# A change to a kernel

A Trainium2 kernel in Tile. Each change is traced through the code before it is run; then its result is given, and at the end why.

## The inputs

From the reference program:

~~~python
D_MODEL = 2048
BATCH = 1
SEQ = 256
DEPTH = 2
N_A_LAYERS = DEPTH // 2
N_B_LAYERS = DEPTH - N_A_LAYERS
CHUNK = 128
A_EXPAND = 2
A_WIDTH = A_EXPAND * D_MODEL
A_GROUPS = 8
A_GROUP_DIM = A_WIDTH // A_GROUPS
B_HEADS = 16
B_HEAD_DIM = D_MODEL // B_HEADS
B_WIDTH = B_HEADS * B_HEAD_DIM
Q_BLOCK = 128
DN_ALPHA = (2.0 * DEPTH) ** 0.25
DN_BETA = (8.0 * DEPTH) ** -0.25
LN_EPS = 1e-5
kernel_name = "yoco_gmlp_stickbreaking_deepnorm"
_drawn_inputs = setup_inputs
def setup_inputs(seed: int = 0) -> dict:
    key = jax.random.key(seed)
    ks = jax.random.split(key, 16)
    f32 = jnp.float32
    x = jax.random.normal(ks[0], (BATCH, SEQ, D_MODEL), f32)
    a_w_in = jax.random.normal(ks[1], (N_A_LAYERS, D_MODEL, 3 * A_WIDTH), f32) * D_MODEL ** -0.5
    a_b_in = 0.02 * jax.random.normal(ks[2], (N_A_LAYERS, 3 * A_WIDTH), f32)
    a_vln_g = 1.0 + 0.02 * jax.random.normal(ks[3], (N_A_LAYERS, A_WIDTH), f32)
    a_vln_b = 0.02 * jax.random.normal(ks[4], (N_A_LAYERS, A_WIDTH), f32)
    a_w_s = jax.random.normal(ks[5], (N_A_LAYERS, A_GROUPS, CHUNK, CHUNK), f32) * CHUNK ** -0.5
    a_b_s = 1.0 + 0.02 * jax.random.normal(ks[6], (N_A_LAYERS, A_GROUPS, CHUNK), f32)
    a_w_out = jax.random.normal(ks[7], (N_A_LAYERS, A_WIDTH, D_MODEL), f32) * (A_WIDTH ** -0.5 * DN_BETA)
    kv_w = jax.random.normal(ks[8], (D_MODEL, 2 * B_WIDTH), f32) * D_MODEL ** -0.5
    b_w_in = jax.random.normal(ks[9], (N_B_LAYERS, D_MODEL, 2 * B_WIDTH), f32) * D_MODEL ** -0.5
    b_w_out = jax.random.normal(ks[10], (N_B_LAYERS, B_WIDTH, D_MODEL), f32) * (B_WIDTH ** -0.5 * DN_BETA)
    ln_g = 1.0 + 0.02 * jax.random.normal(ks[11], (DEPTH, D_MODEL), f32)
    ln_b = 0.02 * jax.random.normal(ks[12], (DEPTH, D_MODEL), f32)
    return {"x": x, "a_w_in": a_w_in, "a_b_in": a_b_in, "a_vln_g": a_vln_g, "a_vln_b": a_vln_b,
            "a_w_s": a_w_s, "a_b_s": a_b_s, "a_w_out": a_w_out, "kv_w": kv_w,
            "b_w_in": b_w_in, "b_w_out": b_w_out, "ln_g": ln_g, "ln_b": ln_b}
def setup_inputs(seed=0):
    import zlib
    import numpy as np
    out = dict(_drawn_inputs(seed))
    spreads = {}
    factors = {'a_b_in': 8.0, 'a_vln_g': 8.0, 'a_vln_b': 8.0, 'a_b_s': 8.0}
    for name, (base, spread) in spreads.items():
        noise = np.random.default_rng([zlib.crc32(name.encode()), seed]).standard_normal(out[name].shape)
        drawn = base * np.exp(spread * noise) if base else spread * noise
        out[name] = __import__('jax').numpy.asarray(drawn.astype(out[name].dtype))
    for name, factor in factors.items():
        out[name] = (out[name] * factor).astype(out[name].dtype)
    return out
~~~

## The kernel

This version passes the check below.

~~~python
from contextlib import ExitStack
from itertools import zip_longest
import concourse.bass as bass
import concourse.tile as tile
from concourse import mybir
from concourse.masks import make_identity
from concourse._compat import with_exitstack
F32 = mybir.dt.float32
F32R = mybir.dt.float32r
AF = mybir.ActivationFunctionType
ALU = mybir.AluOpType
PSUM = bass.MemoryType.PSUM
P = 128
D = 2048
S = 256
NTOK = S // P
AW = 4096
G = 8
NT = 512
KD = D // P
KA = AW // P
HEADS = 16
HPT = NT // P
ALPHA = 4.0 ** 0.25
EPS = 1e-5
SCALE = float(P) ** -0.5
CK = 2
WB = 5
HPINS = {6: (0, 1)}
TAIL = 7
HEAD = 7
ACT_M = (1, 3)
PINS = {4: (0, 1), 5: (2, 3)}
WARM = 5
NP = 2
def plan(nk, hooks={}):
    each = (nk - 2 * NP) // CK
    steps = ["P1", "Q5", "P2", 1, "P6", 1, "U3", "P7", 1, 1, "Q3"] + [1] * (each - 4) + [0, "Q4"] + [0] * (each - 1)
    return [x for i, s in enumerate(steps) for x in [s, *hooks.get(i, ())]]
@with_exitstack
def trunk_kernel(ctx, tc, x, xT, w_in, b_in, vln_g, vln_b, w_sT, b_sT, w_out, kv_w, bw_in, bw_out, ln_g, ln_b, ln_gT, ln_bT, out):
    nc = tc.nc
    const = ctx.enter_context(tc.tile_pool(name="const", bufs=1))
    lead = ctx.enter_context(tc.tile_pool(name="lead", bufs=1))
    wraw = ctx.enter_context(tc.tile_pool(name="wraw", bufs=6))
    wspl = ctx.enter_context(tc.tile_pool(name="wspl", bufs=WB))
    big = ctx.enter_context(tc.tile_pool(name="big", bufs=25))
    bcp = ctx.enter_context(tc.tile_pool(name="bcp", bufs=3))
    small = ctx.enter_context(tc.tile_pool(name="small", bufs=2))
    ps_acc = ctx.enter_context(tc.tile_pool(name="ps_acc", bufs=4, space=PSUM))
    ps_aux = ctx.enter_context(tc.tile_pool(name="ps_aux", bufs=4, space=PSUM))
    uid = [0]
    def nm(s):
        uid[0] += 1
        return f"{s}_{uid[0]}"
    def big_tile(shape, dt, s):
        return big.tile(shape, dt, tag="big", name=nm(s))
    def aux(s):
        return ps_aux.tile([P, NT], F32, tag="aux", name=nm(s))
    def acc_bank(s):
        return ps_acc.tile([P, NT], F32, tag="acc", name=nm(s))
    last_w = []
    def bcast(row, q=nc.gpsimd, after=None):
        t = bcp.tile([P, NT], F32, tag="bc", name=nm("bc"))
        d = q.dma_start(t, row.partition_broadcast(P))
        if after:
            order(after, d)
        return t
    def split(hi, lo, src):
        h = nc.scalar.copy(hi, src)
        return h, nc.vector.tensor_tensor(out=lo, in0=src, in1=hi.bitcast(F32), op=ALU.subtract)
    def order(*ins):
        for a, b in zip(ins, ins[1:]):
            tc.add_manual_dep(b.ins, a.ins.name,
                              mybir.DependencyInfo(mybir.DependencyClass.NoSync, mybir.DependencyReason.DATA),
                              reason="issue order")
    def mm3(acc, ah, al, bh, bl, start, stop, **kw):
        first = nc.tensor.matmul(acc, lhsT=ah, rhs=bh, start=start, stop=False, **kw)
        nc.tensor.matmul(acc, lhsT=ah, rhs=bl, start=False, stop=False, **kw)
        nc.tensor.matmul(acc, lhsT=al, rhs=bh, start=False, stop=stop, **kw)
        return first
    lead.tile([P, P // 8], F32, name="pad")
    xTh = lead.tile([P, KD, S], F32R, name="xTh")
    xTl = lead.tile([P, KD, S], F32R, name="xTl")
    ident = lead.tile([P, P], F32, name="ident")
    ntri = lead.tile([P, P], F32R, name="ntri")
    nones = lead.tile([P, P], F32R, name="nones")
    make_identity(nc, ident)
    zrow = big_tile([P, 512], F32, "zrow")
    nc.vector.memset(zrow, 0.0)
    eps_t = const.tile([P, 1], F32, name="eps_t")
    nc.vector.memset(eps_t, EPS)
    lut = small.tile([P, 1], F32, tag="lut", name="lut", bufs=1)
    nc.scalar.activation(lut, eps_t, AF.Gelu_apprx_tanh)
    wz = big_tile([P, 512], F32R, "wz")
    nc.vector.tensor_copy(wz, zrow)
    warm = aux("warm")
    for i in range(WARM):
        nc.tensor.matmul(warm[:, 0:512], lhsT=wz[:, 0:P], rhs=wz, start=(i == 0), stop=(i == WARM - 1))
    def load_chunk(wv, c, col0, spill=False, ahead=None):
        r = wraw.tile([P, CK, NT], F32, tag="raw", name=nm("raw"))
        src = wv[:, c * CK : (c + 1) * CK, col0 : col0 + NT]
        if not ahead:
            last_w[:] = [nc.sync.dma_start(r, src)]
        if spill:
            wh, wl = big_tile([P, CK, NT], F32R, "wh"), big_tile([P, CK, NT], F32R, "wl")
        else:
            wh = wspl.tile([P, CK, NT], F32R, tag="wh", name=nm("wh"))
            wl = wspl.tile([P, CK, NT], F32R, tag="wl", name=nm("wl"))
        if ahead:
            steps = []
            for j in range(CK):
                x_split = ahead(j - CK)
                nc.sync.dma_start(r[:, j, :], src[:, j, :])
                steps += [split(wh[:, j, :], wl[:, j, :], r[:, j, :]), x_split]
            for engine in zip(*steps):
                order(*engine)
        else:
            split(wh, wl, r)
        return wh, wl
    def gemm(w, col0, nk, stat, evac, tail=0, head=0, ahead=None, halves=False, cuts=1, after=None):
        w_ = NT // cuts
        accs = [ps_acc.tile([P, w_ if tok else NT], F32, tag="acc", name=nm("acc")) for tok in range(NTOK)]
        wv = w.rearrange("(k p) n -> p k n", p=P)
        nch = nk // CK
        wh, wl = [None] * nch, [None] * nch
        def load(c):
            halve = halves and c == 0
            if ahead and not halve:
                ahead(c)
            wh[c], wl[c] = load_chunk(wv, c, col0, spill=nch - tail <= c < nch - WB or c < head - WB, ahead=ahead if halve else None)
        full = [(slice(0, NT), accs[0])], [(slice(0, w_), accs[1])]
        for i in range(1, cuts):
            full[1].append((slice(i * w_, (i + 1) * w_), ps_aux.tile([P, w_], F32, tag="aux", name=nm("acc"))))
        def use(c, toks, pieces=full):
            first = None
            for j in range(CK):
                k = c * CK + j
                sh, sl = stat(k)
                for tok in toks:
                    ts = slice(tok * P, (tok + 1) * P)
                    for cs, acc in pieces[tok]:
                        m = mm3(acc, sh[:, ts], sl[:, ts], wh[c][:, j, cs], wl[c][:, j, cs],
                                start=(k == 0), stop=(k == nk - 1))
                        first = first or m
            return first
        both = list(range(NTOK))
        for c in range(head):
            if c < head - WB:
                load(c)
            else:
                with tc.issue_after(after[0][0] if c < 6 else after[1][0]):
                    load(c)
            first = use(c, [0])
            for m in HPINS.get(c, ()):
                order(after[1][1][m], first)
        for c in range(head):
            use(c, [1])
        for c in range(head, nch - tail):
            load(c)
            use(c, both)
        for c in range(nch - tail, nch):
            load(c)
            use(c, [0])
        if tail:
            pins = evac(0, accs[0]) or {}
            for cs, acc in full[1]:
                for c in range(nch - tail, nch):
                    first = use(c, [1], (None, [(cs, acc)]))
                    for t in pins.get(c - (nch - tail), ()):
                        order(t, first)
                evac(1, acc, cs)
        else:
            for tok in both:
                evac(tok, accs[tok])
    kw = dict(skip_group_check=True)
    def a_forms(h, l, p):
        raw = big_tile([P, 2 * p, S], F32, "ar")
        nc.vector.tensor_tensor(out=raw, in0=h.bitcast(F32), in1=l.bitcast(F32), op=ALU.add)
        a11, a21, a12, a22 = [raw[:, k * p : (k + 1) * p, t * P : (t + 1) * P] for k in range(2) for t in range(2)]
        f = big_tile([P, 4, p, P], F32, "af")
        fh, fl = big_tile([P, 4, p, P], F32R, "afh"), big_tile([P, 4, p, P], F32R, "afl")
        for i, (a, b, op) in enumerate([(a21, a22, ALU.subtract), (f[:, 0], a11, ALU.subtract),
                                        (a11, a21, ALU.subtract), (a12, f[:, 1], ALU.add)]):
            nc.vector.tensor_tensor(out=f[:, i], in0=a, in1=b, op=op)
        split(fh, fl, f)
        return fh, fl
    def block(w, cols, nk, stat, forms, p, plan, snap, final):
        wv = w.rearrange("(k p) n -> p k n", p=P)
        b = [None] * 4
        def bank(i):
            if b[i] is None:
                b[i] = (aux if i in (1, 2) else acc_bank)("acc")
                return b[i], True
            return b[i], False
        def load(k, half):
            r = wraw.tile([P, CK, NT], F32, tag="raw", name=nm("raw"))
            nc.sync.dma_start(r[:, 0:p, :], wv[:, k : k + p, cols[half] : cols[half] + NT])
            return r[:, 0:p, :]
        def add(dst, src):
            nc.vector.tensor_tensor(out=dst, in0=dst, in1=src, op=ALU.add)
        raw = {}
        def product(i, src, a):
            wh = wspl.tile([P, CK, NT], F32R, tag="wh", name=nm("wh"))
            wl = wspl.tile([P, CK, NT], F32R, tag="wl", name=nm("wl"))
            split(wh[:, 0:p, :], wl[:, 0:p, :], src)
            acc, new = bank(i)
            for j in range(p):
                ah, al = a(j)
                mm3(acc, ah, al, wh[:, j, :], wl[:, j, :], new and j == 0, j == p - 1, **kw)
            return acc
        def quarter(k0, tok):
            def a(j):
                return tuple(t[:, tok * P : (tok + 1) * P] for t in stat(k0 + j))
            return a
        def form(i):
            return lambda j: (forms[0][:, i, j, :], forms[1][:, i, j, :])
        def P1():
            raw["x"], raw["y"], raw["z"] = load(0, 0), load(0, 1), load(p, 1)
            snap("P1", product(1, raw["x"], quarter(0, 0)))
            add(raw["x"], raw["y"])
        def Q5():
            snap("Q5", product(2, raw["x"], form(0)))
            add(raw["x"], raw["z"])
        def U3():
            add(raw["y"], raw["z"])
        def P2():
            raw["w"] = load(p, 0)
            product(0, raw["w"], quarter(p, 0))
        def P6():
            snap("P6", product(1, raw["x"], form(1)))
            add(raw["x"], raw["w"])
        def P7():
            snap("P7", product(1, raw["y"], form(2)))
        def Q3():
            product(2, raw["z"], form(3))
        def Q4():
            product(1, raw["x"], quarter(p, 1))
        steps = dict(P1=P1, Q5=Q5, P2=P2, P6=P6, U3=U3, P7=P7, Q3=Q3, Q4=Q4)
        left = {h: [2 * p + c * CK for c in range((nk - 2 * p) // CK)] for h in (0, 1)}
        def use(half, k0, wh, wl, toks):
            first = None
            for j in range(CK):
                k = k0 + j
                sh, sl = stat(k)
                for tok in toks:
                    ts = slice(tok * P, (tok + 1) * P)
                    acc, new = bank(2 * half + tok)
                    m = mm3(acc, sh[:, ts], sl[:, ts], wh[:, j, :], wl[:, j, :], new, k == nk - 1, **kw)
                    first = first or m
            return first
        for s in plan:
            if callable(s) or isinstance(s, str):
                steps.get(s, s)()
                continue
            k = left[s].pop(0)
            wh, wl = load_chunk(wv, k // CK, cols[s])
            use(s, k, wh, wl, (1, 0) if s else (0, 1))
            if not left[s]:
                for tok in range(NTOK):
                    final(tok, s, b[2 * s + tok])
    snapped = []
    def bias_block(w, cols, nk, stat, forms, p, plan, dst, then):
        def snap(name, acc):
            d = dst(*dict(P1=(0, 0), Q5=(1, 1), P6=(0, 1), P7=(1, 1))[name])
            snapped[:] = [nc.vector.tensor_tensor(out=d, in0=d, in1=acc, op=ALU.add if name in ("P1", "Q5") else ALU.subtract)]
        def final(tok, half, acc):
            d = dst(tok, half)
            nc.vector.tensor_tensor(out=d, in0=d, in1=acc, op=ALU.add)
            then(tok, half)
        block(w, cols, nk, stat, forms, p, plan, snap, final)
    def rsqrt_var(mv, s, fill=None):
        ve = small.tile([P, 1], F32, tag="ve", name=nm("ve"))
        nc.vector.tensor_scalar(out=ve, in0=mv[:, 1:2], scalar1=EPS, scalar2=None, op0=ALU.add)
        sd = small.tile([P, 1], F32, tag="sd", name=nm("sd"))
        nc.scalar.activation(sd, ve, AF.Sqrt)
        y0 = small.tile([P, 1], F32, tag="y0", name=nm("y0"))
        fillers = fill() if fill else []
        chain = [nc.vector.reciprocal(y0, sd)]
        t = small.tile([P, 1], F32, tag="nt", name=nm("nt"))
        chain.append(nc.vector.tensor_scalar(out=t, in0=y0, scalar1=y0, scalar2=ve, op0=ALU.mult, op1=ALU.mult))
        t2 = small.tile([P, 1], F32, tag="nt2", name=nm("nt2"))
        chain.append(nc.vector.tensor_scalar(out=t2, in0=t, scalar1=-0.5, scalar2=1.5, op0=ALU.mult, op1=ALU.add))
        y1 = small.tile([P, 1], F32, tag="y1", name=nm(s))
        chain.append(nc.vector.tensor_tensor(out=y1, in0=y0, in1=t2, op=ALU.mult))
        order(*[i for pair in zip_longest(fillers, chain) for i in pair if i is not None])
        return y1, chain[-1]
    def aggregate(stats, s, fill=None):
        mv = small.tile([P, 2], F32, tag="mv", name=nm("mv"))
        nc.vector.bn_aggr(mv, stats)
        return mv, *rsqrt_var(mv, s, fill and (lambda: fill(mv)))
    def ln_apply(dst, src, mv, rstd, g, b):
        nc.vector.scalar_tensor_tensor(out=dst, in0=src, scalar=mv[:, 0:1], in1=g, op0=ALU.subtract, op1=ALU.mult)
        nc.vector.scalar_tensor_tensor(out=dst, in0=dst, scalar=rstd, in1=b, op0=ALU.mult, op1=ALU.add)
    xTv = xT.rearrange("(k p) t -> p k t", p=P)
    def load_xT(a, b, q):
        xr = big_tile([P, b - a, S], F32, "xTr")
        q.dma_start(xr, xTv[:, a:b, :])
        for i in range(a, b, 2):
            e = min(i + 2, b)
            done = split(xTh[:, i:e, :], xTl[:, i:e, :], xr[:, i - a : e - a, :])
        return done
    def xstat(k):
        return xTh[:, k, :], xTl[:, k, :]
    def x_ahead(c):
        if c < 0:
            return load_xT(c + CK, c + CK + 1, nc.scalar)
        else:
            load_xT(c * CK, (c + 1) * CK, nc.sync)
    def bias_tile(s, c, q):
        t = big_tile([P, NTOK, NT], F32, s)
        for tok in range(NTOK):
            q.dma_start(t[:, tok, :], b_in[c : c + NT].partition_broadcast(P))
        return t
    vt = []
    vstats = big_tile([P, NTOK, G, 6], F32, "vstats")
    for n in range(2):
        v = big_tile([P, NTOK, NT], F32, "v")
        vt.append(v)
        bias = []
        def ahead(c, n=n, bias=bias):
            if n == 0 and c < 0:
                return x_ahead(c)
            if n == 0:
                x_ahead(c)
            if c == 5:
                bias.append(bcast(b_in[AW + n * NT : AW + (n + 1) * NT], nc.sync, after=last_w[0]))
        def evac_v(tok, acc, v=v, bias=bias, n=n):
            nc.vector.tensor_tensor(out=v[:, tok, :], in0=acc, in1=bias[0], op=ALU.add)
            nc.scalar.activation(v[:, tok, :], v[:, tok, :], AF.Gelu_apprx_tanh)
            nc.vector.bn_stats(vstats[:, tok, n, :], v[:, tok, :])
        gemm(w_in, AW + n * NT, KD, xstat, evac_v, ahead=ahead, halves=n == 0)
        if n == 0:
            xforms = a_forms(xTh[:, 0 : 2 * NP, :], xTl[:, 0 : 2 * NP, :], NP)
    for n in range(2, G, 2):
        pair = [bias_tile("v", AW + (n + i) * NT, nc.sync) for i in range(2)]
        vt += pair
        def v_then(tok, half, pair=pair, n=n):
            d = pair[1 - half][:, tok, :]
            nc.scalar.activation(d, d, AF.Gelu_apprx_tanh)
            nc.vector.bn_stats(vstats[:, tok, n + 1 - half, :], d)
        bias_block(w_in, (AW + (n + 1) * NT, AW + n * NT), KD, xstat, xforms, NP, plan(KD),
                   lambda tok, half, pair=pair: pair[1 - half][:, tok, :], v_then)
    wsh = big_tile([P, G, P], F32R, "wsh")
    wsl = big_tile([P, G, P], F32R, "wsl")
    wsr = big_tile([P, G, P], F32, "wsr")
    nc.sync.dma_start(wsr, w_sT.rearrange("g s t -> s g t"))
    nc.gpsimd.affine_select(out=wsr, in_=wsr, pattern=[[0, G], [1, P]], base=0, channel_multiplier=-1,
                            compare_op=ALU.is_ge, fill=0.0)
    split(wsh, wsl, wsr)
    bs = const.tile([P, G], F32, name="bs")
    nc.sync.dma_start(bs, b_sT)
    vmv, vrs = [], []
    def v_stats():
        for tok in range(NTOK):
            m, r, _ = aggregate(vstats[:, tok, :, :], f"vrs{tok}")
            m2 = const.tile([P, 2], F32, name=f"vmv{tok}")
            r2 = const.tile([P, 1], F32, name=f"vrstd{tok}")
            nc.vector.tensor_copy(m2, m)
            nc.vector.tensor_copy(r2, r)
            vmv.append(m2)
            vrs.append(r2)
    zTh, zTl = [], []
    vsp = {}
    def v_norm(n):
        gam = bcast(vln_g[n * NT : (n + 1) * NT])
        bet = bcast(vln_b[n * NT : (n + 1) * NT])
        v = vt[n]
        vsp[n] = vh, vl = big_tile([P, NTOK, NT], F32R, "vh"), big_tile([P, NTOK, NT], F32R, "vl")
        with tc.issue_after(snapped[0].ins):
            for tok in range(NTOK):
                ln_apply(v[:, tok, :], v[:, tok, :], vmv[tok], vrs[tok], gam, bet)
                split(vh[:, tok, :], vl[:, tok, :], v[:, tok, :])
    def z_transpose(gt):
        zh = big_tile([P, HPT, S], F32R, "zh")
        zl = big_tile([P, HPT, S], F32R, "zl")
        zTh.append(zh)
        zTl.append(zl)
        for half in range(2):
            tp = aux("ztp")
            for kk in range(2):
                for tok in range(NTOK):
                    c = (2 * half + kk) * P
                    nc.tensor.transpose(out=tp[:, (kk * NTOK + tok) * P : (kk * NTOK + tok + 1) * P],
                                        in_=gt[:, tok, c : c + P], identity=ident)
            hs = slice(2 * half, 2 * half + 2)
            split(zh[:, hs, :], zl[:, hs, :], tp.rearrange("p (k t) -> p k t", k=2))
    zforms = []
    def z_forms():
        zforms.extend(a_forms(zTh[0], zTl[0], NP))
    after_block = []
    for n in range(G):
        cols = (2 * AW + n * NT, n * NT)
        gt, u = [bias_tile(t, c, nc.gpsimd) for t, c in zip("gu", cols)]
        def ug_then(tok, half, gt=gt, u=u, n=n):
            if half:
                vh, vl = vsp[n]
                nc.scalar.activation(u[:, tok, :], u[:, tok, :], AF.Gelu_apprx_tanh)
                mp = aux("mix")
                mm3(mp, wsh[:, n, :], wsl[:, n, :], vh[:, tok, :], vl[:, tok, :], True, True)
                nc.vector.scalar_tensor_tensor(out=u[:, tok, :], in0=mp, scalar=bs[:, n : n + 1], in1=u[:, tok, :],
                                               op0=ALU.add, op1=ALU.mult)
            else:
                nc.scalar.activation(gt[:, tok, :], gt[:, tok, :], AF.Silu)
                nc.vector.tensor_tensor(out=gt[:, tok, :], in0=gt[:, tok, :], in1=u[:, tok, :], op=ALU.mult)
        hooks = {3: after_block, 9: [v_stats] * (n == 0) + [lambda n=n: v_norm(n)], 16: [z_forms] * (n == G - 1)}
        bias_block(w_in, cols, KD, xstat, xforms, NP, plan(KD, hooks),
                   lambda tok, half, gt=gt, u=u: (gt, u)[half][:, tok, :], ug_then)
        after_block = [lambda gt=gt: z_transpose(gt)]
    def residual_gemm(w, nk, stat, forms, rt, layer, finish, fill=None, cuts=1, hooks={}):
        groups = 3 + cuts
        stats = [small.tile([P, groups, 6], F32, tag=f"st{tok}{cuts}", name=nm("st"), bufs=1) for tok in range(NTOK)]
        gb, evacs = [], []
        def load_gb():
            for m in range(4):
                cs = slice(m * NT, (m + 1) * NT)
                lt = big_tile([P, 2, NT], F32, "lgb")
                g, b = lt[:, 0, :], lt[:, 1, :]
                nc.gpsimd.dma_start(g, ln_g[layer, cs].partition_broadcast(P))
                nc.gpsimd.dma_start(b, ln_b[layer, cs].partition_broadcast(P))
                gb.append((g, b))
        def snap(name, acc, n):
            tok, half = dict(P1=(0, 0), Q5=(1, 1), P6=(0, 1), P7=(1, 1))[name]
            r = rt[n + 1 - half][:, tok, :]
            if name == "P7":
                nc.vector.tensor_tensor(out=r, in0=r, in1=acc, op=ALU.subtract)
            else:
                nc.vector.scalar_tensor_tensor(out=r, in0=r, scalar=ALPHA, in1=acc, op0=ALU.mult,
                                               op1=ALU.subtract if name == "P6" else ALU.add)
        for n in range(4):
            last = n == 3
            paired = n < 2
            def evac(tok, acc, cs=slice(0, NT), n=n, last=last, paired=paired):
                r = rt[n][:, tok, cs]
                with tc.high_priority():
                    if paired and (tok, n % 2) != (1, 1):
                        nc.vector.tensor_tensor(out=r, in0=r, in1=acc, op=ALU.add)
                    else:
                        nc.vector.scalar_tensor_tensor(out=r, in0=r, scalar=ALPHA, in1=acc, op0=ALU.mult, op1=ALU.add)
                    if last and cuts > 1 and tok == 0:
                        for i in range(cuts):
                            nc.vector.bn_stats(stats[tok][:, n + i, :], rt[n][:, tok, i * NT // cuts : (i + 1) * NT // cuts])
                    else:
                        nc.vector.bn_stats(stats[tok][:, n + cs.start * cuts // NT, :], r)
                    if last and cs.stop == NT:
                        mv, rstd, ins = aggregate(stats[tok], "lrs", fill and (lambda mv: fill(tok, mv, gb)))
                        return finish(tok, mv, rstd, gb, ins)
            if not paired:
                if last:
                    load_gb()
                gemm(w, n * NT, nk, stat, evac, tail=TAIL if last else 0, cuts=cuts if last else 1)
            elif n % 2:
                ends = evacs.pop(), evac
                block(w, (n * NT, (n - 1) * NT), nk, stat, forms, NP, plan(nk, hooks),
                      lambda name, acc, n=n: snap(name, acc, n - 1),
                      lambda tok, half, acc, ends=ends: ends[1 - half](tok, acc))
            else:
                evacs.append(evac)
        return gb
    xv = x.rearrange("(c p) n -> p c n", p=P)
    rt = []
    for n in range(4):
        r = big_tile([P, NTOK, NT], F32, "r")
        nc.gpsimd.dma_start(r, xv[:, :, n * NT : (n + 1) * NT])
        rt.append(r)
    gT = const.tile([P, KD], F32, name="gT")
    bT = const.tile([P, KD], F32, name="bT")
    nc.gpsimd.dma_start(gT, ln_gT)
    nc.gpsimd.dma_start(bT, ln_bT)
    anchor = []
    def center(tok, mv, gb, m):
        r = rt[m][:, tok, :]
        return nc.vector.scalar_tensor_tensor(out=r, in0=r, scalar=mv[:, 0:1], in1=gb[m][0], op0=ALU.subtract, op1=ALU.mult)
    def fill1(tok, mv, gb):
        return [center(tok, mv, gb, m) for m in range(1)]
    def finish1(tok, mv, rstd, gb, ins):
        last = []
        anchor.append((ins.ins, last))
        for m in range(4):
            r = rt[m][:, tok, :]
            g, b = gb[m]
            with tc.issue_after(ins.ins):
                if m in ACT_M:
                    nc.vector.tensor_scalar(out=r, in0=r, scalar1=mv[:, 0:1], scalar2=rstd, op0=ALU.subtract, op1=ALU.mult)
                else:
                    if m >= 1:
                        center(tok, mv, gb, m)
                    nc.vector.scalar_tensor_tensor(out=r, in0=r, scalar=rstd, in1=b, op0=ALU.mult, op1=ALU.add)
            tp = aux("xtp")
            for kk in range(4):
                c = slice(kk * P, (kk + 1) * P)
                t = nc.tensor.transpose(out=tp[:, c], in_=r[:, c], identity=ident)
            last.append(t)
            if m in ACT_M:
                xf = bcp.tile([P, NT], F32, tag="bc", name=nm("xf"))
                for kk in range(4):
                    c, k = slice(kk * P, (kk + 1) * P), 4 * m + kk
                    nc.scalar.activation(xf[:, c], tp[:, c], AF.Identity, scale=gT[:, k : k + 1], bias=bT[:, k : k + 1])
                tp = xf
            ks, ts = slice(4 * m, 4 * m + 4), slice(tok * P, (tok + 1) * P)
            split(xTh[:, ks, ts], xTl[:, ks, ts], tp.rearrange("p (k t) -> p k t", k=4))
        return {c: [last[m] for m in ms] for c, ms in PINS.items()}
    def zstat(k):
        return zTh[k // HPT][:, k % HPT, :], zTl[k // HPT][:, k % HPT, :]
    gb0 = residual_gemm(w_out, KA, zstat, zforms, rt, 0, finish1, fill=fill1, hooks={3: after_block})
    tri_f = bcp.tile([P, P], F32, tag="bc", name="tri_f")
    nc.vector.memset(tri_f, -1.0)
    nc.vector.tensor_copy(nones, tri_f)
    nc.gpsimd.affine_select(out=tri_f, in_=tri_f, pattern=[[-1, P]], base=0, channel_multiplier=1,
                            compare_op=ALU.is_ge, fill=0.0)
    nc.vector.tensor_copy(ntri, tri_f)
    SC = S + P
    CUMSUM = {3: 0, 5: 1}
    def padded(s):
        t = big_tile([P, 2, NT], F32R, s)
        nc.vector.tensor_copy(t[:, :, 0:P], zero)
        return t
    zero = big_tile([P, 2, P], F32, "zero")
    nc.vector.memset(zero, 0.0)
    def scratch(s, w):
        return bcp.tile([P, 2, w], F32, tag="bc", name=nm(s))
    def diag(t):
        for h in range(2):
            d = t[:, h, 0:S].rearrange("p (c w) -> p c w", w=P)
            nc.gpsimd.affine_select(out=d, in_=d, pattern=[[0, 2], [1, P]], base=-1, channel_multiplier=-1,
                                    compare_op=ALU.is_ge, fill=0.0)
    sps, wts = [], []
    def gemm_T(w, col0, evac, hook=None):
        accs = [ps_acc.tile([P, NT], F32, tag="acc", name=nm("acc")) for _ in range(2)]
        wv = w.rearrange("(k p) n -> p k n", p=P)
        for c in range(KD // CK):
            wh, wl = load_chunk(wv, c, col0)
            first = None
            for i in range(HPT):
                o = accs[i // 2][:, (i % 2) * S : (i % 2 + 1) * S]
                for j in range(CK):
                    k = c * CK + j
                    cs = slice(i * P, (i + 1) * P)
                    m = mm3(o, wh[:, j, cs], wl[:, j, cs], xTh[:, k, :], xTl[:, k, :],
                            start=(k == 0 and i % 2 == 0), stop=(k == KD - 1), **kw)
                    first = first or m
            if hook:
                hook(c, first)
        for i in range(2):
            evac(slice(2 * i, 2 * i + 2), accs[i].rearrange("p (h t) -> p h t", h=2))
    def scores(i, qT, kT):
        (qh, ql), (kh, kl) = qT, kT
        zps = []
        sp = scratch("sp", SC)
        for hh in range(2):
            h = 2 * i + hh
            zp = aux("zp")
            mm3(zp[:, 0:S], kh[:, h, P:S], kl[:, h, P:S], qh[:, h, :], ql[:, h, :], True, False, **kw)
            mm3(zp[:, S : 2 * S], kh[:, h, 0:P], kl[:, h, 0:P], qh[:, h, :], ql[:, h, :], False, False, **kw)
            nc.scalar.activation(sp[:, hh, :], zp[:, P:NT], AF.Abs)
            zps.append(zp)
        nc.scalar.activation(sp, sp, AF.Exp, scale=-1.0)
        nc.scalar.activation(sp, sp, AF.Ln, bias=1.0)
        for hh in range(2):
            nc.vector.scalar_tensor_tensor(out=sp[:, hh, :], in0=zps[hh][:, P:NT], scalar=0.0, in1=sp[:, hh, :],
                                           op0=ALU.max, op1=ALU.add)
        diag(sp)
        return zps, sp
    def weights(zps, sp, i, after):
        sph, spl = sps
        split(sph[:, :, P:NT], spl[:, :, P:NT], sp)
        w = scratch("w", SC)
        for hh, zp in enumerate(zps):
            for s_ in (sph, spl):
                m = nc.tensor.matmul(zp[:, P:NT], lhsT=ntri, rhs=s_[:, hh, P:NT], start=False, stop=False, **kw)
                order(after, m)
            for s_ in (sph, spl):
                m = nc.tensor.matmul(zp[:, S : 2 * S], lhsT=nones, rhs=s_[:, hh, 0:S], start=False, stop=s_ is spl, **kw)
                order(after, m)
            nc.scalar.activation(w[:, hh, :], zp[:, P:NT], AF.Exp)
        diag(w)
        split(wts[i][0][:, :, P:NT], wts[i][1][:, :, P:NT], w)
    def weighted(i, v, sg, z2h, z2l):
        vh, vl = v
        wh, wl = wts[i]
        op = aux("op")
        for hh in range(2):
            h = 2 * i + hh
            hs = slice(h * P, (h + 1) * P)
            o = op[:, hh * S : (hh + 1) * S]
            mm3(o, vh[:, 0, hs], vl[:, 0, hs], wh[:, hh, S:NT], wl[:, hh, S:NT], hh == 0, False, **kw)
            mm3(o, vh[:, 1, hs], vl[:, 1, hs], wh[:, hh, 0:S], wl[:, hh, 0:S], False, hh == 1, **kw)
        z2 = scratch("z2", S)
        i2 = slice(2 * i, 2 * i + 2)
        nc.vector.tensor_tensor(out=z2, in0=op.rearrange("p (h t) -> p h t", h=2), in1=sg[:, i2, :], op=ALU.mult)
        split(z2h[:, i2, :], z2l[:, i2, :], z2)
    z2s = []
    for j in range(4):
        v = big_tile([P, NTOK, NT], F32R, "avh"), big_tile([P, NTOK, NT], F32R, "avl")
        gemm(kv_w, D + j * NT, KD, xstat, lambda tok, acc, v=v: split(v[0][:, tok, :], v[1][:, tok, :], acc),
             head=HEAD if j == 0 else 0, after=anchor)
        if j == 0:
            sps += [padded("sph"), padded("spl")]
            wts += [(padded("wth"), padded("wtl")) for _ in range(HPT // 2)]
        kT = big_tile([P, HPT, S], F32R, "kTh"), big_tile([P, HPT, S], F32R, "kTl")
        gemm_T(kv_w, j * NT, lambda i, acc, kT=kT: split(kT[0][:, i, :], kT[1][:, i, :], acc))
        qT = big_tile([P, HPT, S], F32R, "qTh"), big_tile([P, HPT, S], F32R, "qTl")
        def evac_q(i, acc, qT=qT):
            h, l = qT[0][:, i, :], qT[1][:, i, :]
            nc.scalar.mul(h, acc, SCALE)
            nc.vector.scalar_tensor_tensor(out=l, in0=acc, scalar=SCALE, in1=h.bitcast(F32), op0=ALU.mult, op1=ALU.subtract)
        gemm_T(bw_in, j * NT, evac_q)
        if j == 0:
            for m in ACT_M:
                (g, b), r = gb0[m], rt[m]
                for t, op in ((g, ALU.mult), (b, ALU.add)):
                    nc.vector.tensor_tensor(out=r, in0=r, in1=t.unsqueeze(1).to_broadcast([P, NTOK, NT]), op=op)
        pre = nc.scalar.preload_act_table_set("natural_log_exp_and_others")
        tc.keep_in_program_order(pre)
        zz = [scores(i, qT, kT) for i in range(HPT // 2)]
        def hook(c, first, zz=zz):
            if c in CUMSUM:
                weights(*zz[CUMSUM[c]], CUMSUM[c], first)
        sg = big_tile([P, HPT, S], F32, "sg")
        gemm_T(bw_in, D + j * NT, lambda i, acc, sg=sg: nc.scalar.activation(sg[:, i, :], acc, AF.Silu), hook)
        z2h, z2l = big_tile([P, HPT, S], F32R, "z2h"), big_tile([P, HPT, S], F32R, "z2l")
        z2s.append((z2h, z2l))
        for i in range(HPT // 2):
            weighted(i, v, sg, z2h, z2l)
        if j == 0:
            z2forms = a_forms(z2h, z2l, NP)
    def z2stat(k):
        h, l = z2s[k // HPT]
        return h[:, k % HPT, :], l[:, k % HPT, :]
    ov = out.rearrange("(c p) n -> p c n", p=P)
    def fill2(tok, mv, gb):
        return [center(tok, mv, gb, m) for m in range(3)]
    def finish2(tok, mv, rstd, gb, ins):
        steps = [ins]
        for m in range(4):
            r, b = rt[m][:, tok, :], gb[m][1]
            w_ = NT // 2 if m == 3 else NT
            for c in range(0, NT, w_):
                cs = slice(c, c + w_)
                steps.append(nc.vector.scalar_tensor_tensor(out=r[:, cs], in0=r[:, cs], scalar=rstd, in1=b[:, cs],
                                                            op0=ALU.mult, op1=ALU.add))
                nc.sync.dma_start(ov[:, tok, m * NT + c : m * NT + c + w_], r[:, cs])
            if m + 3 < 4:
                steps.append(center(tok, mv, gb, m + 3))
        order(*steps)
    residual_gemm(bw_out, KD, z2stat, z2forms, rt, 1, finish2, fill=fill2, cuts=2)
_INS = ["x", "xT", "w_in", "b_in", "vln_g", "vln_b", "w_sT", "b_sT", "w_out", "kv_w", "bw_in", "bw_out", "ln_g", "ln_b", "ln_gT", "ln_bT"]
def kernel(x, a_w_in, a_b_in, a_vln_g, a_vln_b, a_w_s, a_b_s, a_w_out, kv_w, b_w_in, b_w_out, ln_g, ln_b):
    import numpy as np
    import concourse.bacc as bacc
    from concourse.bass_utils import run_bass_kernel_spmd
    c = np.ascontiguousarray
    x = np.asarray(x)
    arrays = {
        "x": c(x[0]),
        "xT": c(x[0].T),
        "w_in": c(a_w_in[0]),
        "b_in": c(a_b_in[0]),
        "vln_g": c(a_vln_g[0]),
        "vln_b": c(a_vln_b[0]),
        "w_sT": c(np.asarray(a_w_s)[0].transpose(0, 2, 1)),
        "b_sT": c(np.asarray(a_b_s)[0].T),
        "w_out": c(a_w_out[0]),
        "kv_w": c(kv_w),
        "bw_in": c(b_w_in[0]),
        "bw_out": c(b_w_out[0]),
        "ln_g": c(ln_g),
        "ln_b": c(ln_b),
        "ln_gT": c(np.asarray(ln_g)[0].reshape(KD, P).T),
        "ln_bT": c(np.asarray(ln_b)[0].reshape(KD, P).T),
    }
    nc = bacc.Bacc("TRN2", target_bir_lowering=False, num_devices=1)
    args = [nc.dram_tensor(f"in_{n}", arrays[n].shape, mybir.dt.from_np(arrays[n].dtype), kind="ExternalInput").ap()
            for n in _INS]
    args.append(nc.dram_tensor("out_0", (S, D), F32, kind="ExternalOutput").ap())
    with tile.TileContext(nc, schedule_with_timeline_sim=True) as tc:
        trunk_kernel(tc, *args)
    r = run_bass_kernel_spmd(nc, [{f"in_{n}": arrays[n] for n in _INS}], core_ids=[0])
    return r.results[0]["out_0"].reshape(1, S, D)
~~~

## The check

Each version is built for the chip and then run in the instruction-level simulator with its race detector on. The run must end, and the outputs must be finite and agree with the reference within bounds. A version can fail by a data race, a semaphore race, a deadlock, NaN or inf, wrong values, a read of memory that it has not written, or a refusal by the build. The simulator fills memory that was never written with NaN and refuses most reads of bytes that still belong to an earlier tile. Tile gives a tile its slot at its first write; tiles of one tag take their slots in the order in which the code first writes them, while other ready work may be reordered; a deadlock over slots is found when the kernel is built.

## Change 1, to the kernel above

~~~diff
--- before.py
+++ after.py
@@ -28,6 +28,7 @@
 WB = 5
 HPINS = {6: (0, 1)}
 TAIL = 7
+LAST = 3
 HEAD = 7
 ACT_M = (1, 3)
 PINS = {4: (0, 1), 5: (2, 3)}
@@ -80,8 +81,8 @@
         nc.tensor.matmul(acc, lhsT=al, rhs=bh, start=False, stop=stop, **kw)
         return first
     lead.tile([P, P // 8], F32, name="pad")
-    xTh = lead.tile([P, KD, S], F32R, name="xTh")
-    xTl = lead.tile([P, KD, S], F32R, name="xTl")
+    xT2 = lead.tile([P, KD, 2, S], F32R, name="xT2")
+    xTh, xTl = xT2[:, :, 0, :], xT2[:, :, 1, :]
     ident = lead.tile([P, P], F32, name="ident")
     ntri = lead.tile([P, P], F32R, name="ntri")
     nones = lead.tile([P, P], F32R, name="nones")
@@ -307,10 +308,12 @@
             return load_xT(c + CK, c + CK + 1, nc.scalar)
         else:
             load_xT(c * CK, (c + 1) * CK, nc.sync)
-    def bias_tile(s, c, q):
+    def bias_tile(s, c, q, after=None):
         t = big_tile([P, NTOK, NT], F32, s)
         for tok in range(NTOK):
-            q.dma_start(t[:, tok, :], b_in[c : c + NT].partition_broadcast(P))
+            d = q.dma_start(t[:, tok, :], b_in[c : c + NT].partition_broadcast(P))
+            if after:
+                order(after, d)
         return t
     vt = []
     vstats = big_tile([P, NTOK, G, 6], F32, "vstats")
@@ -331,23 +334,28 @@
             nc.vector.bn_stats(vstats[:, tok, n, :], v[:, tok, :])
         gemm(w_in, AW + n * NT, KD, xstat, evac_v, ahead=ahead, halves=n == 0)
         if n == 0:
+            ahead_v = [bias_tile("v", AW + (n + i) * NT, nc.sync) for i in range(2, 4)]
             xforms = a_forms(xTh[:, 0 : 2 * NP, :], xTl[:, 0 : 2 * NP, :], NP)
+    wsh = big_tile([P, G, P], F32R, "wsh")
+    wsl = big_tile([P, G, P], F32R, "wsl")
     for n in range(2, G, 2):
-        pair = [bias_tile("v", AW + (n + i) * NT, nc.sync) for i in range(2)]
+        pair = list(ahead_v)
         vt += pair
+        def next_v(n=n):
+            if n + 2 < G:
+                ahead_v[:] = [bias_tile("v", AW + (n + i) * NT, nc.sync, after=last_w[0]) for i in range(2, 4)]
+            else:
+                wsr = big_tile([P, G, P], F32, "wsr")
+                order(last_w[0], nc.sync.dma_start(wsr, w_sT.rearrange("g s t -> s g t")))
+                nc.gpsimd.affine_select(out=wsr, in_=wsr, pattern=[[0, G], [1, P]], base=0, channel_multiplier=-1,
+                                        compare_op=ALU.is_ge, fill=0.0)
+                split(wsh, wsl, wsr)
         def v_then(tok, half, pair=pair, n=n):
             d = pair[1 - half][:, tok, :]
             nc.scalar.activation(d, d, AF.Gelu_apprx_tanh)
             nc.vector.bn_stats(vstats[:, tok, n + 1 - half, :], d)
-        bias_block(w_in, (AW + (n + 1) * NT, AW + n * NT), KD, xstat, xforms, NP, plan(KD),
+        bias_block(w_in, (AW + (n + 1) * NT, AW + n * NT), KD, xstat, xforms, NP, plan(KD, {14: [next_v]}),
                    lambda tok, half, pair=pair: pair[1 - half][:, tok, :], v_then)
-    wsh = big_tile([P, G, P], F32R, "wsh")
-    wsl = big_tile([P, G, P], F32R, "wsl")
-    wsr = big_tile([P, G, P], F32, "wsr")
-    nc.sync.dma_start(wsr, w_sT.rearrange("g s t -> s g t"))
-    nc.gpsimd.affine_select(out=wsr, in_=wsr, pattern=[[0, G], [1, P]], base=0, channel_multiplier=-1,
-                            compare_op=ALU.is_ge, fill=0.0)
-    split(wsh, wsl, wsr)
     bs = const.tile([P, G], F32, name="bs")
     nc.sync.dma_start(bs, b_sT)
     vmv, vrs = [], []
@@ -525,24 +533,35 @@
             nc.gpsimd.affine_select(out=d, in_=d, pattern=[[0, 2], [1, P]], base=-1, channel_multiplier=-1,
                                     compare_op=ALU.is_ge, fill=0.0)
     sps, wts = [], []
-    def gemm_T(w, col0, evac, hook=None):
-        accs = [ps_acc.tile([P, NT], F32, tag="acc", name=nm("acc")) for _ in range(2)]
+    def gemm_T(w, col0, pool, evac, hook=None):
+        accs = [pool("acc") for _ in range(HPT)]
         wv = w.rearrange("(k p) n -> p k n", p=P)
-        for c in range(KD // CK):
-            wh, wl = load_chunk(wv, c, col0)
+        nch = KD // CK
+        chunks = [None] * nch
+        def use(c, i):
+            wh, wl = chunks[c]
             first = None
-            for i in range(HPT):
-                o = accs[i // 2][:, (i % 2) * S : (i % 2 + 1) * S]
-                for j in range(CK):
-                    k = c * CK + j
-                    cs = slice(i * P, (i + 1) * P)
-                    m = mm3(o, wh[:, j, cs], wl[:, j, cs], xTh[:, k, :], xTl[:, k, :],
-                            start=(k == 0 and i % 2 == 0), stop=(k == KD - 1), **kw)
-                    first = first or m
+            for j in range(CK):
+                k = c * CK + j
+                cs = slice(i * P, (i + 1) * P)
+                m = nc.tensor.matmul(accs[i], lhsT=wh[:, j, cs], rhs=xT2[:, k, :, :], start=(k == 0), stop=False, **kw)
+                first = first or m
+                nc.tensor.matmul(accs[i][:, 0:S], lhsT=wl[:, j, cs], rhs=xTh[:, k, :], start=False, stop=(k == KD - 1), **kw)
+            return first
+        for c in range(nch - LAST):
+            chunks[c] = load_chunk(wv, c, col0)
+            first = [use(c, i) for i in range(HPT)][0]
             if hook:
                 hook(c, first)
-        for i in range(2):
-            evac(slice(2 * i, 2 * i + 2), accs[i].rearrange("p (h t) -> p h t", h=2))
+        for c in range(nch - LAST, nch):
+            chunks[c] = load_chunk(wv, c, col0)
+        for i in range(HPT):
+            first = [use(c, i) for c in range(nch - LAST, nch)][0]
+            if hook:
+                hook(nch - LAST + i, first)
+            t = scratch("half", S)[:, 0, :]
+            nc.scalar.copy(t, accs[i][:, S : 2 * S])
+            evac(i, accs[i][:, 0:S], t)
     def scores(i, qT, kT):
         (qh, ql), (kh, kl) = qT, kT
         zps = []
@@ -598,13 +617,17 @@
             sps += [padded("sph"), padded("spl")]
             wts += [(padded("wth"), padded("wtl")) for _ in range(HPT // 2)]
         kT = big_tile([P, HPT, S], F32R, "kTh"), big_tile([P, HPT, S], F32R, "kTl")
-        gemm_T(kv_w, j * NT, lambda i, acc, kT=kT: split(kT[0][:, i, :], kT[1][:, i, :], acc))
+        def evac_k(i, acc, t, kT=kT):
+            nc.vector.tensor_tensor(out=t, in0=acc, in1=t, op=ALU.add)
+            split(kT[0][:, i, :], kT[1][:, i, :], t)
+        gemm_T(kv_w, j * NT, aux, evac_k)
         qT = big_tile([P, HPT, S], F32R, "qTh"), big_tile([P, HPT, S], F32R, "qTl")
-        def evac_q(i, acc, qT=qT):
+        def evac_q(i, acc, t, qT=qT):
             h, l = qT[0][:, i, :], qT[1][:, i, :]
-            nc.scalar.mul(h, acc, SCALE)
-            nc.vector.scalar_tensor_tensor(out=l, in0=acc, scalar=SCALE, in1=h.bitcast(F32), op0=ALU.mult, op1=ALU.subtract)
-        gemm_T(bw_in, j * NT, evac_q)
+            nc.vector.tensor_tensor(out=t, in0=acc, in1=t, op=ALU.add)
+            nc.scalar.mul(h, t, SCALE)
+            nc.vector.scalar_tensor_tensor(out=l, in0=t, scalar=SCALE, in1=h.bitcast(F32), op0=ALU.mult, op1=ALU.subtract)
+        gemm_T(bw_in, j * NT, acc_bank, evac_q)
         if j == 0:
             for m in ACT_M:
                 (g, b), r = gb0[m], rt[m]
@@ -617,7 +640,10 @@
             if c in CUMSUM:
                 weights(*zz[CUMSUM[c]], CUMSUM[c], first)
         sg = big_tile([P, HPT, S], F32, "sg")
-        gemm_T(bw_in, D + j * NT, lambda i, acc, sg=sg: nc.scalar.activation(sg[:, i, :], acc, AF.Silu), hook)
+        def evac_g(i, acc, t, sg=sg):
+            nc.vector.tensor_tensor(out=t, in0=acc, in1=t, op=ALU.add)
+            nc.scalar.activation(sg[:, i, :], t, AF.Silu)
+        gemm_T(bw_in, D + j * NT, acc_bank, evac_g, hook)
         z2h, z2l = big_tile([P, HPT, S], F32R, "z2h"), big_tile([P, HPT, S], F32R, "z2l")
         z2s.append((z2h, z2l))
         for i in range(HPT // 2):
~~~

### Trace

1. Diff, hunk by hunk.
 - `LAST = 3` is new.
 - `xTh`, `xTl` become views of one `xT2` tile [P, 16, 2, 256] in F32R.
 - `bias_tile` gains `after`.
 - The v tiles for n=2..7 load earlier through `ahead_v` and `next_v`, hooked at plan index 14. `wsr` and the `split` that writes `wsh`, `wsl` move into the last v block. All use tag "big".
 - `gemm_T` takes a bank maker, uses four banks, two matmuls per k in place of mm3, a three-chunk ending, and a "half" scratch of tag "bc".
 - `evac_k`, `evac_q`, `evac_g` take `(i, acc, t)`.

2. `xT2` space. Before: two tiles of 16·256·4 = 16384 B. After: 16·2·256·4 = 32768 B. The growth is zero, and `ident`, `ntri` and `nones` keep their sizes.

3. Who writes `xT2`? `load_xT` splits into `xTh[:, i:e, :]` and `xTl[:, i:e, :]`, and over c = 0..7 (chunk 0 in halves, through `ahead(-2)` and `ahead(-1)`, giving k=0 and k=1) all k are covered. In `finish1`, `split(xTh[:, ks, ts], xTl[:, ks, ts], ...)` with m=0..3 and tok=0,1 covers k 0..15 and tokens 0..255 in both halves. Every byte that `rhs=xT2[:, k, :, :]` reads is written as F32R before `gemm_T`. The `.bitcast(F32)` keeps element size, so the strided view stays legal for it.

4. Could one shared tile cause a dependency cycle? If overlap were judged coarsely, an `xTl` write would also wait for an `xTh` write. The backward edges are those of `order(*engine)`: on ScalarE w_c0, x_c0, w_c1, x_c1; on VectorE w_s0, x_s0, w_s1, x_s1. An added edge x_c1 after x_s0 leads back to w_s0 and w_c0 only, so there is no cycle. In the head of the first kv gemm, `HPINS` makes chunk 6 follow tok 1's transposes; nothing forces a head matmul before them, so an extra wait would only delay.

5. v tiles by index. After gemm n=0, `ahead_v` uses `range(2, 4)` with n=0: tiles 2 and 3. Loop n=2: `pair = list(ahead_v)` copies them, and `next_v` makes AW+(4,5)·NT. Loop n=4: pair is 4,5, and it makes 6,7. Loop n=6: n+2=8, so the else arm loads `wsr`. The slice assignment changes `ahead_v`, not the copied `pair`. `vt` order is v0, v1, 2..7; v1 is appended in the n=1 trip before `vt += pair`. Right.

6. Does index 14 exist, and is `last_w` set? plan(16): each=6; indices 0–10 fixed, 11–12 are 1, 13 is 0, 14 is "Q4", 15–19 are 0. The hook runs after Q4, following chunk loads through `load_chunk`, which set `last_w`. The manual edge goes from an earlier sync DMA to a later one, so it points forward.

7. Big slots, 25 of 4096 B. After gemm n=0: vstats, v0, v2, v3. Then raw, f (temporary), afh, afl. With v1: 7 held. Block n=2 adds 2 (9), n=4 adds 2 (11), n=6 adds wsr, wsh, wsl (14). No spill tile occurs, because these gemms have head and tail 0. Entering the u/g loop, 13 are held as before: vstats, 8 v, 2 forms, 2 ws. `wsh` and `wsl` are written by `split(wsh, wsl, wsr)` before any `mix` matmul. No slot starvation arises there.

8. `gemm_T` arithmetic. The first matmul writes wh·xh to columns 0..255 and wh·xl to 256..511; the second adds wl·xh to 0..255. The evacuation adds both halves. That is the same three products. Sizes: rhs 2·256 = 512 moving columns, output 512 fp32 = 2048 B, one bank. rhs has two free dims against one in the output, but 512 elements each and contiguous in `xT2`. The printed code does not show the builder's shape test; element counts agree.

9. Accumulation bits. Each `accs[i]` is its own bank. At k=0 the start matmul clears the bank and writes all 512 columns; every later matmul adds. Columns 256..511 never get a stop. The Trainium skill's PSUM page says `last_mm` has no observable effect, and `scores` already reads `zp[:, P:NT]` after stop=False under `skip_group_check`. The missing stop loses nothing.

10. Chunks. nch=8: c=0..4 are used at once, four i each; then chunks 5,6,7 load and each i runs 5,6,7. For i=3 the last matmul is k=15. wspl has 5 slots and 3 are held, so two remain for loads ahead. Every use follows its load in code, so no cycle forms.

11. Hooks. c=0..4 call hook with 0..4; then 5..8 for i=0..3. `CUMSUM` has 3 and 5, each met once. `weights` for pair 1 runs after use of i=0. `first` is a real matmul in both arms.

12. PSUM banks. K takes four aux banks; `zp` takes four aux afterwards, each free after `evac_k`. The v gemm uses two acc banks, Q four acc, gate four acc while the four `zp` banks stay in aux. With pair 1's `weights` in the gate's ending, no new aux tile is demanded until `weighted`. `op` waits for a `zp` whose last reader is Exp into `w`, already issued. Total is 8 banks, no cycle.

13. "bc" slots, 3 of 3072 B. Could "half" starve? In the gate: sp0, sp1 held, w0 takes the third at hook 3. sp0 is free after its split, so w1 can be placed at hook 5. The half for i=0 is first written after that and takes the slot of w0 or sp1, both freed by splits that depend on nothing later. Each next half needs at most an earlier one read by Silu. For K and Q, halves precede both `sp` tiles in code and need only their own gemm. The order drains.

14. Evacuation operands. `nc.scalar.copy(t, accs[i][:, S:2S])` reads PSUM, writes SBUF F32. `tensor_tensor(out=t, in0=acc, in1=t)` has one PSUM input, as the skill's PSUM page requires of VectorE. In `evac_q`, h = t·SCALE rounded and l = t·SCALE − h, both from `t`. `kT` and `sg` slices are [P, 256], matching `t`. In-place `out=t` has equal patterns.

15. Reads while the PE runs on: accs[0] is evacuated while i=1 fills another bank, so the matmuls of i=1 and the reads of accs[0] share no bank; the copy and the add that read accs[0] are ordered through `t`. Silu falls between Exp uses only in engine order; a table load before each is the compiler's work by the skill's ScalarE page.

16. Weighing: no fault was found. The riskiest new access is the 512-column read `xT2[:, k, :, :]`, closed by the `split(xTh[:, ks, ts], xTl[:, ks, ts], ...)` of `finish1` for values and by one bank per `pool("acc")` for the output. Remaining doubt is a builder check on the 3-D rhs and the tight "bc" slots. The forecast is a pass.

Verdict before the run: it passes the check (chance of passing: 85 in 100).

### Result

The version passed the check. It also gave the right result on a Trainium2 chip.

## Why change 1 passed

A near version read memory that it had not written, or went out of bounds:

~~~text
RuntimeError: Attempt to read data for sbuf tensor wth_1110_5889 (id: 1030) accessed memory that's potentially conflicting with
  - zh_706_3709 (line 58, id: 655)
~~~

From that version to this one:

~~~diff
--- before.py
+++ after.py
@@ -557,6 +557,7 @@
             chunks[c] = load_chunk(wv, c, col0)
         for i in range(HPT):
-            for c in range(nch - LAST, nch):
-                use(c, i)
+            first = [use(c, i) for c in range(nch - LAST, nch)][0]
+            if hook:
+                hook(nch - LAST + i, first)
             t = scratch("half", S)[:, 0, :]
             nc.scalar.copy(t, accs[i][:, S : 2 * S])
~~~

The easiest place to break is the hook that carries `weights`. `CUMSUM = {3: 0, 5: 1}` needs calls with c=3 and c=5, but the first loop of the new `gemm_T` stops at nch - LAST = 5, so it reaches only c=0..4. Call 5 comes solely from `hook(nch - LAST + i, first)`, at i=0.

The near version ends without that call. `weights` for pair 1 never runs, so `wts[1]` holds only the zeros that `padded` puts in columns 0 to 127. `weighted(1, ...)` then reads all 512 columns, through `wh[:, hh, S:NT]` and `wh[:, hh, 0:S]`. The bytes of columns 128 to 511 still belong to a former tile of tag "big". The message says exactly that: a read of a `wth` tile conflicts with a `zh` tile. It does not say which pair's `wth`; the code leaves only pair 1's, since pair 0's is filled at c=3.

In the passing version `first` is the matmul of `use(5, 0)`, so the cumulative matmuls of pair 1 are also ordered behind real work. The deciding rule, that the simulator refuses most reads of bytes that still belong to an earlier tile, comes from the description of the check and shows in the message; the missing call comes from the code. No chip run of the near version is shown.

The trace in hindsight. Step 11 decided it: hooks 0..4, then 5..8, so 3 and 5 are each met once. It did not follow what an absent call 5 would leave unwritten in `wts[1]`, but it closed the real risk. Recounted: the hook at plan index 14 follows "Q4", 13 "big" tiles are held at the u/g loop, "bc" slots are 3072 B. Step 8 left the builder's shape test for `rhs=xT2[:, k, :, :]` open, unprinted; the pass settles that it is accepted. The doubt over "bc" slots that step 16 kept is settled by the build. Step 15 rested on the compiler pass for table loads that the skill's ScalarE page describes; the right result on the chip agrees with it.

To carry over. When a loop that fires callbacks by index is shortened and its tail moved elsewhere, list every index that the callback table names and find the call that still delivers each one, then check which tile stays unwritten if one is lost.
